# A change to a kernel

A Trainium2 kernel in raw Bass. Each change is traced through the code before it is run; then its result is given, and at the end why.

## The inputs

From the reference program:

~~~python
D_MODEL = 1024
BATCH = 1
SEQ = 512
DEPTH = 2
HEAD_DIM = 64
MIX_WIDTH = D_MODEL
HG_WIDTH = MIX_WIDTH // 4
S5_WIDTH = MIX_WIDTH // 4
ATTN_WIDTH = MIX_WIDTH - HG_WIDTH - S5_WIDTH
HG_HEADS = HG_WIDTH // HEAD_DIM
HG_CHUNK = 16
ATTN_HEADS = ATTN_WIDTH // HEAD_DIM
KV_HEADS = 2
KV_WIDTH = KV_HEADS * HEAD_DIM
Q_BLOCK = 128
ROPE_THETA = 10000.0
GRID_W = 64
S5_CH_PER_GROUP = 16
S5_GROUPS = S5_WIDTH // S5_CH_PER_GROUP
S5_STATE = 64
N_EXPERT_GROUPS = 4
EXPERTS_PER_GROUP = 8
N_EXPERTS = N_EXPERT_GROUPS * EXPERTS_PER_GROUP
TOP_K_IN_GROUP = 2
EXPERT_FF = D_MODEL // 2
MOE_BLOCK = 128
NORM_EPS = 1e-6
IN_SPLITS = (HG_WIDTH, HG_WIDTH, HG_WIDTH, HG_WIDTH, HG_WIDTH, ATTN_WIDTH, KV_WIDTH, KV_WIDTH, S5_WIDTH)
IN_WIDTH = sum(IN_SPLITS)
IN_OFFSETS = tuple(sum(IN_SPLITS[:i + 1]) for i in range(len(IN_SPLITS) - 1))
kernel_name = "hybrid_hgrn2_gqa_s5_hmoe_encoder"
~~~

The reference program's inputs, by name, type and shape:

~~~text
x: float32 [1, 512, 1024]
norm1_g: float32 [2, 1024]
w_in: float32 [2, 1024, 2304]
hgrn_lower_bounds: float32 [2, 2, 256]
hgrn_norm_g: float32 [2, 64]
attn_q_norm_g: float32 [2, 64]
attn_k_norm_g: float32 [2, 64]
s5_a_re: float32 [2, 2, 16, 64]
s5_a_im: float32 [2, 2, 16, 64]
s5_log_dt: float32 [2, 2, 16]
s5_b_re: float32 [2, 2, 16, 64, 16]
s5_b_im: float32 [2, 2, 16, 64, 16]
s5_c_re: float32 [2, 2, 16, 16, 64]
s5_c_im: float32 [2, 2, 16, 16, 64]
s5_d: float32 [2, 256]
s5_w_glu: float32 [2, 256, 256]
s5_b_glu: float32 [2, 256]
w_out: float32 [2, 1024, 1024]
norm2_g: float32 [2, 1024]
router_group_w: float32 [2, 1024, 4]
router_group_b: float32 [2, 4]
router_expert_w: float32 [2, 1024, 32]
router_expert_b: float32 [2, 32]
expert_w_gate: float32 [2, 32, 1024, 512]
expert_w_up: float32 [2, 32, 1024, 512]
expert_w_down: float32 [2, 32, 512, 1024]
final_norm_g: float32 [1024]
~~~

## The kernel

This version passes the check below. Parts that the changes do not touch are left out, as marked.

~~~python
from contextlib import ExitStack
import numpy as np
import concourse.bass as bass
from concourse import mybir
F32 = mybir.dt.float32
I32 = mybir.dt.int32
ALU = mybir.AluOpType
ACT = mybir.ActivationFunctionType
AX = mybir.AxisListType
P = 128
D = 1024
T = 512
L = 2
NB = T // P
KT = D // P
HD = 64
# ... lines 17 to 26 left out
NK = T // SC
NPOW = SC + 1
NE = 32
EG = 4
EPG = NE // EG
FF = 512
FT = FF // P
CAP = 64
GRP = 4
WIN = 96
GC = GRP // 2 * WIN
# ... lines 38 to 45 left out
RW = EG + NE
EPS = 1e-6
SCALE = HD ** -0.5
BIG = 1000.0
NEG = 1.0e30
TWO_PI = 2.0 * np.pi
ROUND = 12582912.0
FAR = 4096.0
def _cols(spec):
    at, out = 0, {}
# ... lines 56 to 65 left out
PACK, PACK_W = _cols([
# ... lines 67 to 71 left out
def trunk(nc, x_in, w_in, w_out, pack, s5p, gains, wg, wu, wd, consts, out):
    ctx = ExitStack()
    with ctx:
# ... lines 75 to 91 left out
        small = sb("small", [P, 64])
# ... lines 93 to 97 left out
        def cst(name):
            a, n = CONST[name]
            return C[:, a:a + n]
# ... lines 101 to 107 left out
        kept = hbuf[:, 0:4096].rearrange("p (b d) -> p b d", b=NB)
        hT = hbuf[:, 4096:8192].rearrange("p (k t) -> p k t", k=KT)
        def tile(buf, at, n=T):
            return buf[:, at:at + n]
        Z = [tile(raw, 512 * i) for i in range(HG)]
# ... lines 113 to 175 left out
        rt = [route[:, 160 * i:160 * i + 160] for i in range(12)]
        rlT = raw[:, 1024:1536]
        pick = raw[:, 0:NB * GC].rearrange("p (b s) -> p b s", b=NB)
        slot_ids = raw[:, 768:768 + GC]
        squares = [raw[:, at:at + D] for at in (2048, 4096, 5120, 6144)]
        second = hbuf[:, 6144:6144 + NB * GC].rearrange("p (b s) -> p b s", b=NB)
# ... lines 182 to 198 left out
        banks = ctx.enter_context(nc.psum_tensor("bank", [P, 8, 512], F32))
        pb = [banks[:, i, :] for i in range(8)]
# ... lines 201 to 210 left out
        mean_sq, rms, rstd = small[:, 36:40], small[:, 44:48], small[:, 40:44]
        def load_w_in(sp, layer, i):
            width = 4096 if i < 4 else 2048
            sp.dma_start(ring[:, i, 0:width], w_in[layer, :, 4096 * i:4096 * i + width]).then_inc(s_win[i], 16)
        names = dict(
# ... lines 216 to 221 left out
            h_k="DVE: k of a head", h_l="ACT: log of the forget gates of a head", h_c="DVE: those summed along chunks",
            h_f="ACT: decay and its inverse of a head", head="DVE: decayed q, k of a head",
            r_sq="ACT: rope squares", r_y="DVE: rope gained tile", r_pe="PE: rope sums",
            r_ln="ACT: rope log mean squares", r_rs="ACT: rope rstd", r_done="DVE: rope tile done",
            ke_t="PE: k_end transposed", ke_e="ACT: k_end^T evacuated", hs_pe="PE: HGRN scores",
            hs_m="DVE: HGRN scores masked", kv="PE: chunk k v of a head",
            kv_e="ACT: chunk k v evacuated, after the decay rows", state="DVE: chunk states",
            ho="PE: HGRN outputs of a pair of heads", ho_s="ACT: HGRN output of a pair, its squares",
            ho_m="PE: HGRN square sums", ho_r="ACT: HGRN logarithms of both pairs, then rstd of each", o_a="DVE: o_a of a pair",
            qk="PE: attention scores", mx="DVE: row maxima",
            ex="ACT: probabilities", pn="DVE: inverse sums of a unit", pt="PE: probabilities transposed",
            pt_e="ACT: transposed probabilities evacuated", pv="PE: attention output of a unit, inverse sums by row",
            pn_e="DVE: inverse sums by row evacuated", o_b="DVE: o_b of a unit", u5="u stored, loaded by chunk, then S5 chunk matrix loaded",
            ang="Pool: S5 angles, denominators",
            bc="Pool: S5 Bt^T, forward Ct, backward Ct, decay rows", tab="Pool: S5 rotations for 32 chunks, then for all",
            kp="PE: S5 kernels of a direction", ke="S5 kernels evacuated", kdiag="DVE: S5 kernel diagonal",
            bt="PE: Bt of a bank", bt_e="ACT: odd banks of Bt evacuated",
            bt_v="DVE: even banks of Bt evacuated",
            xin="PE: S5 chunk inputs of a quarter", xr="DVE: sine, cosine parts of a quarter", xw="PE: sine parts with halves swapped",
            z="DVE: S5 quarters scanned",
            zs="PE: S5 states swapped", xs="DVE: S5 states", y5="PE: S5 outputs", y5_e="ACT: S5 outputs, first half",
# ... lines 243 to 252 stand in the diff
            gu="PE: gate and up", ee="ACT: tanh(gate/2)", ec="DVE: up to tanh(gate/2) read", hid="DVE: hidden rows", ht="PE: hidden transposed", ht_e="DVE: hidden^T evacuated",
            dn="PE: down", ye="ACT: expert rows evacuated", cb="PE: weighted selections turned, rows combined",
            cv="DVE: weighted selections built, those evacuated", moe="DVE: MoE residual, at last the final rows of a block")
        BY_LAYER = ("xp", "xp_e", "gu", "ee", "ec", "hid", "ht", "ht_e", "dn", "ye", "oh", "oc",
# ... lines 257 to 268 stand in the diff
        slot_even = [sem(f"slot{i}") for i in range(3)]
        slot_third = [sem(f"slot{i}") for i in range(6, 9)]
        tenth = [sem("tenth_slot"), sem("eleventh_slot")]
        slots = [slot_even + [sem(f"slot{i}_{j}") for i in range(3, 6)] + slot_third + tenth for j in range(L)]
        y_out = [sem(f"y_rows{i}_stored") for i in range(2)]
        STORED = 16 * LATE // 2
        def of_layer(layer):
            return sems[layer], lambda name: PER_LAYER[name] * layer if name not in BY_LAYER else 0
        def x_ready(engine, layer, b):
            if layer == 0:
                engine.wait_ge(s_x[b], 16)
            else:
                engine.wait_ge(shared["moe"], PER_LAYER["moe"] * (layer - 1) + COMPLETE[b])
# ... lines 282 to 287 left out
        def linker(engine, semaphore, first):
            at = [first]
            def link(ins):
                at[0] += 1
                ins.then_inc(semaphore, 1)
                engine.wait_ge(semaphore, at[0])
# ... lines 294 to 302 left out
        def weights(i):
            width = 512 if i < 4 else 256
# ... lines 305 to 319 left out
        def up_loaded(e, layer):
            mine = [i for i in range(NE) if up_slot(i) == up_slot(e)]
            before = 1 if up_slot(e) == 4 else len(mine) * layer
            return (32 if up_slot(e) == 10 else 16) * (before + mine.index(e) + 1)
        def gate_loaded(e, layer):
            mine = [i for i in range(NE) if gate_slot(i) == gate_slot(e)]
            before = 0 if gate_slot(e) == 3 else len(mine) * layer
            return (32 if gate_slot(e) == 9 else 16) * (before + mine.index(e) + 1)
        def loaded(slot_, e, layer):
            before = (1 if slot_ in (4, 5) else 0) if 3 <= slot_ < 6 else len(range(slot_ // 3, NE, 3)) * layer
# ... lines 330 to 358 left out
        O_BANK, M_BANK = pb[7], (pb[4], pb[5])
        S_BANK, T_BANK, A_BANK = (0, 2), 4, (pb[6], pb[7])
        n_sb = [ring[:, 1, 3584 + P * i:3712 + P * i] for i in range(2)]
        def sync_program(sp, layer):
# ... lines 363 to 383 left out
            sp.wait_ge(s["kdiag"], on("kdiag") + 1)
            for t in range(SC):
                rows = slice(C5 * t, C5 * t + C5)
# ... lines 387 to 407 left out
            sp.dma_start(slot_tile[8], wd[base + 2]).then_inc(slot[8], 16)
            sp.wait_ge(s["y5"], on("y5") + 1)
            sp.dma_start(ring[:, 0, :], wg[base]).then_inc(slot[0], 16)
            sp.dma_start(ring[:, 1, :], wu[base]).then_inc(slot[1], 16)
            sp.dma_start(ring[:, 2, :], wd[base]).then_inc(slot[2], 16)
            sp.dma_start(ring[:, 3, :], wg[layer * NE + 1]).then_inc(slot[3], 16)
            sp.wait_ge(s["o_c"], on("o_c") + 2)
            sp.dma_start(slot_tile[7], wu[base + 2]).then_inc(slot[7], 16)
            sp.wait_ge(s["wo"], on("wo") + 4 * NB)
            sp.dma_start(ring[:, 4, :], wu[base + 1]).then_inc(slot[4], 16)
            sp.dma_start(ring[:, 5, :], wd[base + 1]).then_inc(slot[5], 16)
            sp.dma_start(slot_tile[6], wg[base + 2]).then_inc(slot[6], 16)
# ... lines 420 to 426 stand in the diff
                sp.dma_start(slot_tile[3 * (e % 3) + 2], wd[base + e]).then_inc(slot[3 * (e % 3) + 2], 16)
            for e in range(3, NE):
                sp.wait_ge(s["gu"], e - 2)
                if e + 1 < FOUR_GATES + 3:
                    gate_weights(e + 1)
                elif e >= FOUR_GATES + 3:
                    gate_weights(e)
                if e + 1 < FOUR_UPS + 3:
                    up_weights(e + 1)
                elif e >= FOUR_UPS + 3:
                    up_weights(e)
                if e >= 4:
# ... lines 439 to 451 left out
            sp.wait_ge(s["dest"], on("dest") + 2)
# ... lines 453 to 463 left out
            if layer < L - 1:
                sp.wait_ge(s["dn"], all_done)
                sp.wait_ge(s["moe"], on("moe") + MOE)
# ... lines 467 to 470 left out
        def tensor_program(pe, layer):
            s, on = of_layer(layer)
            slot = slots[layer]
            mm, tr = nc.tensor.matmul, nc.tensor.transpose
            def keep_running(n, bank, to, moving):
                for _ in range(n):
                    mm(pb[bank][:, to], ident, moving, start=True, stop=True)
            def rope(j):
# ... lines 479 to 484 left out
                mm(R_BANK[:, :], cst("head_ones"), rope_sq[j % 2], start=True, stop=True).then_inc(s["r_pe"], 1)
# ... lines 486 to 496 left out
            def group(n):
# ... lines 498 to 522 left out
            def hgrn_scores(hh):
                pe.wait_ge(s["head"], on("head") + hh + 1)
# ... lines 525 to 565 left out
            def scores(u):
                pair, b = divmod(u, NB)
# ... lines 568 to 642 left out
            def projected(n, tiles, bank):
                b, half = divmod(n, 2)
# ... lines 645 to 667 left out
            def bt_turned(q):
# ... lines 669 to 671 left out
                last.then_inc(s["bt"], 1)
            def kernels(way):
                zero_power, i0, Ct = ((SC - 1, 0, Ct_f), (0, 1, Ct_b))[way]
                pe.wait_ge(s["res"], on("res") + way + 1)
# ... lines 676 to 680 left out
                last.then_inc(s["kp"], 1)
# ... lines 682 to 690 left out
            def chunk_inputs(q):
# ... lines 692 to 703 left out
                last.then_inc(s["xin"], 1)
            def sine_parts(q):
                pe.wait_ge(s["xr"], on("xr") + 2 * q + 1)
                mm(X_BANK[q][1][:, :], cst("half_swap"), flat(T2[:, 8 * q:8 * q + 8, :]),
                   start=True, stop=True).then_inc(s["xw"], 1)
# ... lines 709 to 719 left out
            for q in range(4):
                pe.wait_ge(s["z"], on("z") + max(q + 1, 2 + q // 2))
                mm(pb[q][:, :], cst("half_swap"), flat(T2[:, 8 * q:8 * q + 8, :]),
                   start=True, stop=True).then_inc(s["zs"], 1)
            early(4)
            pe.wait_ge(s["u5"], on("u5") + 32 + 16 * SC + 16 * (2 * SC - 1))
            pe.wait_ge(s["xs"], on("xs") + 1)
            for i in range(G5 // 2):
                for part in range(3):
                    for tile_ in range(2):
                        g = i + G5 // 2 * tile_
                        left = (U5[:, g, :], S5[:, g, :], S5[:, G5 + g, :])[part]
# ... lines 732 to 735 left out
            last.then_inc(s["y5"], 1)
            pe.wait_ge(s["y5_e"], on("y5_e") + 1)
            pe.wait_ge(s["y5_v"], on("y5_v") + 1)
            for t in range(SC):
                last = tr(pb[t // 4][:, P * (t % 4):P * (t % 4) + P], Y5[:, t, :, :].rearrange("p g c -> p (g c)"), ident)
            last.then_inc(s["yt"], 1)
            early(5)
            early(6)
            pe.wait_ge(s["z5"], on("z5") + 2)
            for m in range(2):
                for k in range(2):
                    last = mm(pb[m][:, :], pcol("w_glu")[:, 256 * k + P * m:256 * k + P * m + P], yT[k],
                              start=(k == 0), stop=(k == 1))
                last.then_inc(s["glu"], 1)
            early(7)
            pe.wait_ge(s["o_c"], on("o_c") + 2)
            def final(n):
                if n >= 2:
                    pe.wait_ge(s["res"], on("res") + 2 * NB + n - 1)
                projected(n, range(6, KT), pb[n % 2])
            def features(b):
                pe.wait_ge(s["res"], on("res") + 2 * NB + 2 * b + 2)
# ... lines 758 to 766 stand in the diff
                if b == 0:
                    pe.wait_ge(s["lb"], on("lb") + 2)
                for k in range(KT):
                    at = HD * (k % 2)
                    last = mm(pb[3 - b % 2][at:at + HD, P * b:P * b + P], router_w[:, RW * k:RW * k + HD],
                              hT[:, k, P * b:P * b + P], start=(k < 2), stop=(k >= KT - 2))
                last.then_inc(s["rlT"], 1)
            final(0)
            final(1)
            final(2)
            features(0)
            final(3)
            router(0)
            final(4)
            features(1)
            final(5)
            router(1)
# ... lines 784 to 808 stand in the diff
                    for k in range(KT):
                        last = mm(pb[k // 4][:, WIN * (k % 4):WIN * (k % 4) + WIN], x[:, b, P * k:P * k + P],
                                  pick[:, b, 0:WIN], start=(b == 0 and k % 4 == 0),
                                  stop=(b == NB - 1 and k % 4 == 3))
                        if b == NB - 1 and k % 4 == 3:
                            last.then_inc(s["xp"], 1)
            def pick_half(n):
                pe.wait_ge(s["oh"], 2 * NB)
                pe.wait_ge(s["xp_e"], n - 1)
                for i in range(4):
                    k = 4 * (n - 2) + i
                    for b in range(NB):
                        last = mm(pb[n % 2][:, WIN * i:WIN * i + WIN], x[:, b, P * k:P * k + P], pick[:, b, WIN:2 * WIN],
                                  start=(b == 0), stop=(b == NB - 1))
                last.then_inc(s["xp"], 1)
            def pick_part(n):
                group, part = divmod(n, GRP)
                if group == 0:
                    pick_half(n)
                    return
                pe.wait_ge(s["oh"], NB * (group + 2))
# ... lines 830 to 845 left out
            def gate_up(e):
                at = WIN * (e % GRP // 2) + (WIN - CAP) * (e % 2)
# ... lines 848 to 857 left out
            def hidden(e):
# ... lines 859 to 861 left out
                else:
                    pe.wait_ge(s["res"], on("res") + 4 * NB)
# ... lines 864 to 892 left out
            for e in range(NE):
# ... lines 894 to 909 left out
                if e == COUNTED:
                    pe.wait_ge(s["dest"], on("dest") + 2)
# ... lines 912 to 971 left out
        def scalar_program(act, layer):
            s, on = of_layer(layer)
            A = nc.scalar.activation
            link = linker(act, s["act"], on("act"))
            eps = cst("eps")
            def evacuate(n):
# ... lines 978 to 982 left out
                to, of = evac_views(n)
# ... lines 984 to 1002 left out
            def gate_sigmoids():
                act.wait_ge(s["h_e"], on("h_e") + HG)
                for hh in range(HG):
                    ins = A(h_s[hh], Z[hh], ACT.Ln, bias=1.0)
# ... lines 1007 to 1065 left out
            def pair_out(p):
                act.wait_ge(s["ho"], on("ho") + p + 1)
                A(o_rs[p], O_BANK[:, :], ACT.Square)
                A(o_sb[p], O_BANK[:, :], ACT.Copy).then_inc(s["ho_s"], 1)
            def head_rstd():
                for p in range(2):
                    act.wait_ge(s["ho_m"], on("ho_m") + p + 1)
                    ins = A(o_rs[p], M_BANK[p][:, :], ACT.Ln, bias=eps, scale=1.0 / HD)
                ins.then_inc(s["ho_r"], 1)
# ... lines 1075 to 1108 left out
            def probs(u):
                act.wait_ge(s["mx"], on("mx") + u + 1)
                if u >= 2:
                    act.wait_ge(s["pt"], on("pt") + u - 1)
                for i in range(2):
                    ins = A(p_sb[u % 2][:, i, :], pb[S_BANK[u % 2] + i][:, :], ACT.Exp, bias=p_bias[u % 2][:, i:i + 1],
                            accum_out=p_sum[u % 2][:, i:i + 1])
                ins.then_inc(s["ex"], 1)
# ... lines 1117 to 1120 left out
            for u in range(NU):
                act.wait_ge(s["pt"], on("pt") + u + 1)
                if u >= 2:
                    act.wait_ge(s["pv"], on("pv") + u - 1)
                A(pT_sb[u % 2], banks[:, T_BANK:T_BANK + 2, :], ACT.Copy).then_inc(s["pt_e"], 1)
                if u + 2 < NU:
                    probs(u + 2)
            def kernels(way):
                act.wait_ge(s["kp"], on("kp") + way + 1)
                for j in range(4):
                    to = (Kf, Kb)[way][:, j::4, :, :].rearrange("p g i c -> p g (i c)")
                    A(to, pb[6 + way][32 * j:32 * j + C5, :].rearrange("p (g m) -> p g m", g=4),
                      ACT.Copy).then_inc(s["ke"], 1)
            def turned_bank(q):
                act.wait_ge(s["bt"], on("bt") + q + 1)
                A(flat(Bt[:, 4 * q:4 * q + 4, :]), pb[q % 6][:, :], ACT.Copy).then_inc(s["bt_e"], 1)
# ... lines 1137 to 1142 left out
            act.wait_ge(s["y5"], on("y5") + 1)
            A(Y5[:, :, 0:4, :].rearrange("p t g c -> p g t c"),
              pb[4][:, :].rearrange("p (g t c) -> p g t c", g=4, t=SC), ACT.Copy).then_inc(s["y5_e"], 1)
            for i in range(2):
                act.wait_ge(s["ge"], on("ge") + i + 1)
                A(gt[i], gt[i], ACT.Tanh, scale=float(np.sqrt(2.0 / np.pi))).then_inc(s["gx"], 1)
            for i in range(2):
                act.wait_ge(s["glu"], on("glu") + i + 1)
                A(gt[i], pb[i][:, :], ACT.Tanh, scale=1.0, bias=small[:, 56 + i:57 + i]).then_inc(s["gx"], 1)
            A(small[:, 63:64], eps, ACT.Sqrt)
            def square(b):
                act.wait_ge(s["res"], on("res") + 2 * NB + 2 * b + 2)
                return A(squares[b], x[:, b, :], ACT.Square, accum_out=mean_sq[:, b:b + 1])
            def features(b):
                act.wait_ge(s["h2t"], on("h2t") + b + 1)
                A(hT[:, 4:8, P * b:P * b + P], pb[5 + 2 * (b % 2)][:, :].rearrange("p (k t) -> p k t", k=4),
                  ACT.Copy).then_inc(s["h2_a"], 1)
            def router(b):
                act.wait_ge(s["rlT"], on("rlT") + b + 1)
                A(rlT[:, P * b:P * b + P], pb[3 - b % 2][:, P * b:P * b + P], ACT.Copy).then_inc(s["rlT_e"], 1)
            square(0)
            features(0)
            square(1)
            router(0)
            features(1)
# ... lines 1168 to 1181 stand in the diff
                act.wait_ge(s["xp"], n + 1)
                if group >= 2:
                    act.wait_ge(s["gu"], GRP * (group - 1))
                if group == 0:
                    half, at = divmod(part, 2)
                    for i in range(4):
                        k = 4 * at + i
                        ins = A(xT[0][:, k, WIN * half:WIN * half + WIN], pb[n % 2][:, WIN * i:WIN * i + WIN], ACT.Copy,
                                scale=gain2[:, k:k + 1])
                    ins.then_inc(s["xp_e"], 1)
                    return
                for i in range(2):
                    k = 2 * part + i
                    ins = A(xT[group % 2][:, k, :], pb[n % 2][:, GC * i:GC * i + GC], ACT.Copy, scale=gain2[:, k:k + 1])
                ins.then_inc(s["xp_e"], 1)
# ... lines 1197 to 1201 left out
            def rows(e):
# ... lines 1203 to 1206 left out
                A(y_sb[par], pb[5 + par][:, :], ACT.Copy, scale=0.5).then_inc(s["ye"], 1)
# ... lines 1208 to 1210 left out
            for e in range(NE):
# ... lines 1212 to 1218 left out
                if e == NE - 1:
                    act.wait_ge(s["hid"], NE)
                    for j in range(2):
                        i = NB * j + NB - 1
                        A(gate_diag[j], ident, ACT.Copy, scale=gate_w[:, i:i + 1]).then_inc(s["xp_e"], 1)
# ... lines 1224 to 1227 left out
                if e == KEPT_AT:
                    act.wait_ge(s["gu"], KEPT_AT + 1)
                    for b in range(NB):
                        A(kept[:, b, :], x[:, b, :], ACT.Copy, scale=rstd[:, b:b + 1]).then_inc(s["kept"], 1)
                if e == COUNTED:
                    act.wait_ge(s["dest"], on("dest") + 2)
                    n_over = act.value_load(over_i[0:1, NOVER:NOVER + 1], min_val=0, max_val=NOVER)
            with act.If(n_over > 0):
                with act.Fori(0, n_over) as i:
                    act.wait_ge(s["xp"], act.snap(i + NE + 1))
                    act.wait_ge(s["gu"], act.snap(i + NE))
                    for k in range(KT):
                        ins = A(xT[1][:, k, 0:CAP], pb[1][:, CAP * k:CAP * k + CAP], ACT.Copy, scale=gain2[:, k:k + 1])
                    ins.then_inc(s["xp_e"], 1)
# ... lines 1242 to 1246 left out
                    A(y_sb[1], pb[6][:, :], ACT.Copy, scale=0.5).then_inc(s["ye"], 1)
# ... lines 1248 to 1250 left out
        def vector_program(dve, layer):
            s, on = of_layer(layer)
            V = nc.vector
            TS, TT, STT = V.tensor_scalar, V.tensor_tensor, V.scalar_tensor_tensor
            link = linker(dve, s["dve"], on("dve"))
            def evacuate(n):
                dve.wait_ge(s["pe"], on("pe") + n + 1)
                to, of = evac_views(n)
                if 8 <= n < 12:
                    TS(to, of, -69.0, None, ALU.max).then_inc(s["ev_d"], 1)
                else:
                    V.tensor_copy(to, of).then_inc(s["ev_d"], 1)
            dve.wait_ge(s_pack, 16 * layer + 16)
            for n in range(0, KT, 2):
                dve.wait_ge(s["pe"], on("pe") + n + 1)
                TS(hT[:, n, :], pb[n][:, :], pcol("norm1_g")[:, n:n + 1], None, ALU.mult).then_inc(s["ev_d"], 1)
            lb = pcol("lb").rearrange("p (l h) -> p l h", l=L)
            link(TT(lbs[:, 8:12], lb[:, 0, :], lb[:, 1, :], ALU.max))
            for j in range(L):
                ins = TT(lbs[:, 4 * j:4 * j + 4], lb[:, j, :], lbs[:, 8:12], ALU.subtract)
            ins.then_inc(s["lb"], 1)
# ... lines 1272 to 1281 left out
            TT(w_r, w_r, pcol("norm2_g")[:, :, None].broadcast_to([P, KT, RW]), ALU.mult).then_inc(s["lb"], 1)
# ... lines 1283 to 1301 left out
            def gate_sum(hh):
                dve.wait_ge(s["h_l"], on("h_l") + hh + 1)
                dve.wait_ge(s["h_k"], on("h_k") + hh + 1)
                to, of, mask = h_s[hh], h_l[hh], cst("chunk_on")
# ... lines 1306 to 1361 left out
            def states(hh):
# ... lines 1363 to 1370 left out
                for at in range(0, n, SCAN):
# ... lines 1372 to 1374 left out
                    ins = V.tensor_tensor_scan(out=st[HD:P, w][:, ::-1], data0=dec[HD:P, ::-1], data1=kv[HD:P, w][:, ::-1],
# ... lines 1376 to 1404 left out
            def row_max(u):
# ... lines 1406 to 1408 left out
                at = S_BANK[u % 2]
# ... lines 1410 to 1414 left out
            def unit_out(u):
                pair, b = divmod(u, NB)
# ... lines 1417 to 1423 left out
            for u in range(NU):
# ... lines 1425 to 1427 left out
                V.reciprocal(p_inv[u % 2], p_sum[u % 2]).then_inc(s["pn"], 1)
# ... lines 1429 to 1435 left out
            def residual(n, bank, done):
                b, half = divmod(n, 2)
                dve.wait_ge(s["wo"], on("wo") + done)
                xs = x[:, b, 512 * half:512 * half + 512]
                TT(xs, xs, bank[:, :], ALU.add).then_inc(s["res"], 1)
# ... lines 1441 to 1445 left out
            for q in range(0, 8, 2):
                dve.wait_ge(s["bt"], on("bt") + q + 1)
                V.tensor_copy(flat(Bt[:, 4 * q:4 * q + 4, :]), pb[q % 6][:, :]).then_inc(s["bt_v"], 1)
            dve.wait_ge(s["bt"], on("bt") + 8)
            dve.wait_ge(s["kp"], on("kp") + 2)
            dve.wait_ge(s["tab"], on("tab") + 2)
            def rotated(q):
                r = slice(8 * q, 8 * q + 8)
                dve.wait_ge(s["xin"], on("xin") + q + 1)
# ... lines 1455 to 1457 left out
            def scanned(q):
                r = slice(8 * q, 8 * q + 8)
                dve.wait_ge(s["xr"], on("xr") + 2 * q + 2)
                dve.wait_ge(s["xw"], on("xw") + q + 1)
# ... lines 1462 to 1466 left out
                if q == 0:
                    dve.wait_ge(s["ke"], on("ke") + 8)
                    diag_f, diag_b = Kf[:, :, 0, :], Kb[:, :, SC - 1, :]
                    TT(diag_f, diag_f, diag_b, ALU.add).then_inc(s["kdiag"], 1)
# ... lines 1471 to 1484 left out
            for q in range(4):
                r = slice(8 * q, 8 * q + 8)
                dve.wait_ge(s["zs"], on("zs") + q + 1)
                link(TT(T2[:, r, :], pb[q][:, :].rearrange("p (d k) -> p d k", d=8), sinT[:, r, :], ALU.mult))
                to = S5[:, r, 1:NK] if q < 2 else S5[:, r, NK - 2::-1]
                ins = TT(to, T1[:, r, 0:NK - 1], T2[:, r, 0:NK - 1], ALU.subtract)
            ins.then_inc(s["xs"], 1)
            early(4)
            dve.wait_ge(s["y5"], on("y5") + 1)
            V.tensor_copy(Y5[:, :, 4:8, :].rearrange("p t g c -> p g t c"),
                          pb[5][:, :].rearrange("p (g t c) -> p g t c", g=4, t=SC)).then_inc(s["y5_v"], 1)
            dve.wait_ge(s["yt"], on("yt") + 1)
            for m in range(2):
                z, t = yT[m], gt[m]
                for half in range(2):
# ... lines 1500 to 1502 left out
                    ins = STT(out=t3(z), in0=t3(uT[m]), scalar=pcol("s5_d")[:, m:m + 1], in1=y, op0=ALU.mult, op1=ALU.add)
# ... lines 1504 to 1506 left out
                TT(t, t, z, ALU.mult).then_inc(s["ge"], 1)
            dve.wait_ge(s["ge"], on("ge") + 2)
            for m in range(2):
                ins = TS(yT[m], yT[m], 0.25, None, ALU.mult)
            link(ins)
            early(5)
            for m in range(2):
                dve.wait_ge(s["gx"], on("gx") + m + 1)
                STT(out=yT[m], in0=gt[m], scalar=1.0, in1=yT[m], op0=ALU.add, op1=ALU.mult).then_inc(s["z5"], 1)
            early(6)
            for m in range(2):
                z, t = yT[m], gt[m]
                dve.wait_ge(s["gx"], on("gx") + m + 3)
                dve.wait_ge(s["z5"], on("z5") + 2)
                STT(out=uT[m].rearrange("p (k t) -> p t k", t=SC), in0=t.rearrange("p (t k) -> p t k", t=SC), scalar=1.0,
                    in1=z.rearrange("p (t k) -> p t k", t=SC), op0=ALU.add, op1=ALU.mult).then_inc(s["o_c"], 1)
            early(7)
            def features(b):
                dve.wait_ge(s["h2t"], on("h2t") + b + 1)
                V.tensor_copy(hT[:, 0:4, P * b:P * b + P],
                              pb[4 + 2 * (b % 2)][:, :].rearrange("p (k t) -> p k t", k=4)).then_inc(s["h2_d"], 1)
            for n in range(2 * NB):
                residual(n, pb[n % 2], 2 * NB + n + 1)
# ... lines 1530 to 1542 stand in the diff
                return ap[:, :, None].broadcast_to([P, NB, n])
# ... lines 1544 to 1557 stand in the diff
                link(TT(hot, hot, per_block(ids, n), ALU.mult))
                link(V.tensor_reduce(out=first, in_=hot, axis=AX.X, op=ALU.min))
# ... lines 1560 to 1575 stand in the diff
            by_block = lambda ap: ap.rearrange("p (j b) -> p j b", j=2)
            hots, mine = both(4), both(6)
# ... lines 1578 to 1619 stand in the diff
                ids = slot_ids[:, 0:GC]
                for b in range(NB):
                    ins = TS(pick[:, b, :], ids, rel_at[:, b:b + 1], None, ALU.is_equal)
                link(ins)
                for b in range(NB):
                    ins = STT(out=pick[:, b, :], in0=ids, scalar=rel_at[:, NB + b:NB + b + 1], in1=pick[:, b, :],
                              op0=ALU.is_equal, op1=ALU.add)
# ... lines 1627 to 1633 stand in the diff
            link(TT(bump, bump, rows_all, ALU.add))
            link(TS(bump, bump, float(LATE * CAP), None, ALU.min))
            V.tensor_copy(dest_i[:, :], bump).then_inc(s["dest"], 1)
            dve.wait_ge(s["gx2"], on("gx2") + 1)
            link(V.tensor_reduce(out=col[3], in_=g_rel, axis=AX.X, op=ALU.add))
            link(V.reciprocal(col[3], col[3]))
            dve.wait_ge(s["sx"], on("sx") + 1)
            link(TS(col[4], small[:, 32:36], 1.0, None, ALU.add))
            link(V.reciprocal(col[4], col[4]))
            link(TT(gate_w[:, 0:NB], col[4], col[3], ALU.mult))
            link(TT(gate_w[:, NB:2 * NB], gate_w[:, 0:NB], small[:, 32:36], ALU.mult))
            ext, run, base = rt[10][:, 32:64], rt[10][:, 64:96], rt[10][:, 96:128]
            many = route[:, 1760:1760 + NMORE * NE].rearrange("p (e m) -> p e m", m=NMORE)
            beyond = rt[8][:, 0:NE]
            link(TT(beyond, cnt, cap, ALU.subtract))
            link(TT(many, beyond[:, :, None].broadcast_to([P, NE, NMORE]),
                    cst("chunk_end")[:, None, :].broadcast_to([P, NE, NMORE]), ALU.is_gt))
            link(V.tensor_reduce(out=ext, in_=many, axis=AX.X, op=ALU.add))
            link(V.tensor_tensor_scan(out=run, data0=cst("one"), data1=ext, initial=0.0,
# ... lines 1653 to 1670 left out
            V.tensor_copy(over_i[:, NOVER:NOVER + 1], run[:, NE - 1:NE]).then_inc(s["dest"], 1)
            def hidden_of(par, done):
                top, bottom = pb[2 + par][0:CAP, :], pb[2 + par][CAP:P, :]
                STT(out=e_s, in0=e_e, scalar=1.0, in1=top, op0=ALU.add, op1=ALU.mult).then_inc(s["ec"], 1)
# ... lines 1675 to 1686 left out
            def weigh(slots, at):
                for b in range(NB):
                    for j, to in enumerate((weighted, weighted_t)):
                        i = NB * j + b
                        ins = TS(to[:, b, :].rearrange("p (o s) -> p o s", o=2), slots[:, None, :].broadcast_to([P, 2, CAP]),
# ... lines 1692 to 1701 left out
            def gathered_rows(b):
                dve.wait_ge(s_rows[b], 32 * layer + 32)
                for j in range(2):
                    if j:
                        dve.wait_ge(s["moe"], on("moe") + GATHERED[b])
                    i = NB * j + b
                    STT(out=x[:, b, :], in0=gathered[2 * b + j], scalar=gate_w[:, i:i + 1], in1=x[:, b, :],
                        op0=ALU.mult, op1=ALU.add).then_inc(s["moe"], 1)
                dve.wait_ge(s["moe"], on("moe") + GATHERED[b] + 1)
# ... lines 1711 to 1713 left out
            def combined(b):
                dve.wait_ge(s["cb"], b + 3)
                add_block(b).then_inc(s["moe"], 1)
# ... lines 1717 to 1743 left out
            with dve.If(n_over > 0):
                dve.wait_ge(s["moe"], on("moe") + MOE)
                with dve.Fori(0, n_over) as i:
# ... lines 1747 to 1766 left out
                    for b in range(NB):
                        ins = add_block(b)
                    ins.then_inc(s["oc"], 2)
                    dve.wait_ge(s["oc"], dve.snap(i * 4 + 4))
        def pool_program(pool, layer):
            s, on = of_layer(layer)
            G = nc.gpsimd
            TS, TT = G.tensor_scalar, G.tensor_tensor
# ... lines 1775 to 1808 left out
            def turns(n):
# ... lines 1810 to 1817 left out
                ins = TT(sinT[:, :, hi], sinT[:, :, hi], t, ALU.add)
# ... lines 1819 to 1883 left out
            def times(to, dg, i0, n, down_, pr, pi, vr, vi, tmp_):
# ... lines 1885 to 2015 left out
def kernel(**inputs):
# ... lines 2017 to 2021 left out
    head = lambda at, i: np.arange(at + HD * i, at + HD * i + HD)
# ... lines 2023 to 2030 left out
    def put(name, value):
        at, n = PACK[name]
# ... lines 2033 to 2048 left out
    both = lambda v: np.concatenate([v, v], axis=1)
# ... lines 2050 to 2053 left out
    def put5(name, value):
        at, n = S5P[name]
# ... lines 2056 to 2073 left out
~~~

## The check

Each version is built for the chip and then run in the instruction-level simulator with its race detector on. The run must end, and the outputs must be finite and agree with the reference within bounds. A version can fail by a data race, a semaphore race, a deadlock, NaN or inf, wrong values, a read of memory that it has not written, or a refusal by the build. The simulator fills memory that was never written with NaN and refuses most reads of bytes that still belong to an earlier tile.

## Change 1, to the kernel above

~~~diff
--- before.py
+++ after.py
@@ -243,10 +243,10 @@
             y5_v="DVE: S5 outputs, second half", yt="PE: S5 outputs feature-major", ge="DVE: gelu argument", gx="ACT: gelu, then GLU tanh", z5="DVE: gelu",
             glu="PE: GLU products", o_c="DVE: o_c of a tile",
             wo="PE: output projection groups", res="DVE: residual added", rms2="ACT: norm 2 root mean squares",
-            kept="ACT: rows of x times inverse root mean squares kept for overflow blocks", h2t="PE: x^T of a block",
+            kept="ACT: rows of x times inverse root mean squares kept for overflow blocks", h2t="PE: x^T of a block, of the last one in halves",
             h2_d="DVE: x^T of a block, first half evacuated", h2_a="ACT: second half evacuated",
-            rlT="PE: router products of a block", rlT_e="ACT: those evacuated", rl="PE: router products by token", gs="DVE: group logits less maximum", gx2="ACT: group exp",
-            sel="DVE: first expert selected, second, difference of both", sx="ACT: exp of the second's difference", cnt="PE: positions and counts",
+            rlT="PE: router products of a block", rlT_e="ACT: those evacuated", rl="PE: router products of a block by token", gs="DVE: group logits less maximum", gx2="ACT: group exp",
+            sel="DVE: both experts selected, difference of their logits", sx="ACT: exp of the second's difference", cnt="PE: positions and counts",
             dest="DVE: destinations, then weights and overflow blocks", oc="DVE: selection chain",
             oh="DVE: selection matrix of a group of experts",
             xp="PE: two tiles of a group's tokens, feature-major", xp_e="ACT: those evacuated, at last the diagonals of two weights of the last block",
@@ -257,12 +257,12 @@
                     "cb", "cv")
         PER_LAYER = dict(
             u5=400, s5p=16, s5b=16, pe=26, ke_t=4, hs_pe=4, kv=4, r_pe=5, ho=2, qk=16, ho_m=2,
-            pt=16, pv=16, wo=16, bt=8, kp=2, xin=4, xw=4, zs=4, y5=1, yt=1, glu=2, h2t=4, rlT=4, rl=1, cnt=1,
+            pt=16, pv=16, wo=16, bt=8, kp=2, xin=4, xw=4, zs=4, y5=1, yt=1, glu=2, h2t=5, rlT=4, rl=4, cnt=1,
             ev_a=17, prep=3, h_e=4, act=2, h_s=4, sig_e=4, h_l=4, h_f=4, q_copy=8, r_sq=5, ke_e=4,
             kv_e=4, r_ln=5, r_rs=5, ho_s=2, ex=16, ho_r=3, pt_e=16, bt_e=4, ke=8, y5_e=1, gx=4, h2_a=4,
             rlT_e=4, rms2=1, gx2=1, sx=1, ev_d=9, dve=160, lb=3, h_k=4, q_silu=4, h_c=4, head=4, r_y=5, hs_m=4,
             r_done=5, state=4, mx=16, pn=16, o_a=2, pn_e=16, o_b=16, res=16, bt_v=4, xr=8, z=4,
-            kdiag=1, xs=1, y5_v=1, ge=2, z5=2, o_c=2, h2_d=4, kept=4, sel=3, gs=1, dest=2, moe=10, h=4, pool=154,
+            kdiag=1, xs=1, y5_v=1, ge=2, z5=2, o_c=2, h2_d=4, kept=4, sel=2, gs=1, dest=2, moe=10, h=4, pool=154,
             ang=2, tab=2, bc=4)
         shared = {k: sem(f"s_{k}") for k in names if k not in BY_LAYER}
         sems = [{**shared, **{k: sem(f"s_{k}_{j}") for k in BY_LAYER}} for j in range(L)]
@@ -420,7 +420,7 @@
             sp.wait_ge(s["rms2"], on("rms2") + 1)
             sp.wait_ge(s["rlT"], on("rlT") + NB)
             gate_weights(3)
-            sp.wait_ge(s["oh"], 1)
+            sp.wait_ge(s["oh"], NB + 1)
             up_weights(3)
             def down_weights(e):
                 sp.wait_ge(s["dn"], e - 2)
@@ -758,9 +758,15 @@
                 if b >= 2:
                     pe.wait_ge(s["h2_d"], on("h2_d") + b - 1)
                     pe.wait_ge(s["h2_a"], on("h2_a") + b - 1)
-                for k in range(KT):
+                turned_tiles(b, range(KT))
+            def turned_tiles(b, tiles):
+                for k in tiles:
                     last = tr(pb[4 + 2 * (b % 2) + k // 4][:, P * (k % 4):P * (k % 4) + P], x[:, b, P * k:P * k + P], ident)
                 last.then_inc(s["h2t"], 1)
+            def by_token(b):
+                pe.wait_ge(s["rlT_e"], on("rlT_e") + b + 1)
+                mm(pb[0][:, HD * b:HD * b + RW], rlT[:, P * b:P * b + P], cst("fold"),
+                   start=True, stop=True).then_inc(s["rl"], 1)
             def router(b):
                 pe.wait_ge(s["h2_d"], on("h2_d") + b + 1)
                 pe.wait_ge(s["h2_a"], on("h2_a") + b + 1)
@@ -784,25 +790,29 @@
             final(6)
             features(2)
             final(7)
-            features(3)
+            last_block = NB - 1
+            pe.wait_ge(s["res"], on("res") + 2 * NB + 2 * last_block + 1)
+            pe.wait_ge(s["h2_d"], on("h2_d") + last_block - 1)
+            pe.wait_ge(s["h2_a"], on("h2_a") + last_block - 1)
+            turned_tiles(last_block, range(4))
+            by_token(0)
+            by_token(1)
+            pe.wait_ge(s["res"], on("res") + 2 * NB + 2 * last_block + 2)
+            turned_tiles(last_block, range(4, KT))
             router(2)
             router(3)
-            for b in range(NB):
-                pe.wait_ge(s["rlT_e"], on("rlT_e") + b + 1)
-                last = mm(pb[0][:, HD * b:HD * b + RW], rlT[:, P * b:P * b + P], cst("fold"), start=True, stop=True)
-            last.then_inc(s["rl"], 1)
-            keep_running(3, 5, slice(0, T), x[:, 0, 0:T])
-            for j in range(2):
-                pe.wait_ge(s["sel"], on("sel") + j + 1)
-                hot = rt[4 + j][:, 0:NB * NE].rearrange("p (b e) -> p b e", b=NB)
-                width = P if j else P + NE
-                mm(pb[7][:, 0:width], cst("before"), rt[4 + j][:, 0:width], start=(j == 0), stop=False)
-                for c in range(NB):
-                    last = mm(pb[7][:, NE * (c + 1):P + NE].rearrange("p (b e) -> p b e", e=NE), cst("ones"),
-                              hot[:, c, :][:, None, :].broadcast_to([P, NB - c, NE]),
-                              start=False, stop=(j == 1 and c == NB - 1))
+            by_token(2)
+            by_token(3)
+            keep_running(4, 5, slice(0, T), x[:, 0, 0:T])
+            pe.wait_ge(s["sel"], on("sel") + 1)
+            hot = rt[8][:, 0:NB * NE].rearrange("p (b e) -> p b e", b=NB)
+            mm(pb[7][:, 0:P + NE], cst("before"), rt[8][:, 0:P + NE], start=True, stop=False)
+            for c in range(NB):
+                last = mm(pb[7][:, NE * (c + 1):P + NE].rearrange("p (b e) -> p b e", e=NE), cst("ones"),
+                          hot[:, c, :][:, None, :].broadcast_to([P, NB - c, NE]),
+                          start=False, stop=(c == NB - 1))
             last.then_inc(s["cnt"], 1)
-            keep_running(3, 5, slice(0, T), x[:, 0, 0:T])
+            keep_running(2, 5, slice(0, T), x[:, 0, 0:T])
             def pick_block_by_block():
                 for b in range(NB):
                     pe.wait_ge(s["oh"], b + 1)
@@ -1168,14 +1178,15 @@
             square(2)
             router(1)
             features(2)
+            act.wait_ge(s["h2t"], on("h2t") + NB)
+            A(hT[:, 0:4, P * 3:P * 4], pb[6][:, :].rearrange("p (k t) -> p k t", k=4), ACT.Copy).then_inc(s["h2_a"], 1)
             link(square(3))
             A(rms, mean_sq, ACT.Sqrt, bias=eps, scale=1.0 / D).then_inc(s["rms2"], 1)
-            features(3)
             router(2)
             router(3)
             act.wait_ge(s["gs"], on("gs") + 1)
             A(rt[1][:, 0:16], rt[1][:, 0:16], ACT.Exp).then_inc(s["gx2"], 1)
-            act.wait_ge(s["sel"], on("sel") + 3)
+            act.wait_ge(s["sel"], on("sel") + 2)
             A(small[:, 32:36], small[:, 28:32], ACT.Exp).then_inc(s["sx"], 1)
             def picked(n):
                 group, part = divmod(n, GRP)
@@ -1530,13 +1541,17 @@
                 if n in (2, 4, 6):
                     features(n // 2 - 1)
             cap = rt[10][:, 0:NE]
+            dve.wait_ge(s["h2t"], on("h2t") + NB + 1)
+            V.tensor_copy(hT[:, 4:8, P * 3:P * 4], pb[7][:, :].rearrange("p (k t) -> p k t", k=4)).then_inc(s["h2_d"], 1)
             for i in range(GC // CAP):
                 TS(slot_ids[:, CAP * i:CAP * i + CAP], cst("slot_id"), float(CAP * i), None, ALU.add)
-            features(3)
             dve.wait_ge(s["rms2"], on("rms2") + 1)
-            V.memset(rt[4][:, P:P + NE], 0.0)
-            V.memset(cap, float(CAP))
-            link(V.reciprocal(rstd, rms))
+            V.reciprocal(rstd, rms)
+            from_right = rt[11][:, 0:WIN]
+            TS(from_right[:, 0:CAP], cst("slot_id"), -1.0, float(WIN - 1), ALU.mult, ALU.add)
+            TS(from_right[:, CAP:WIN], cst("slot_id")[:, 0:WIN - CAP], -1.0, float(WIN - 1 - CAP), ALU.mult, ALU.add)
+            V.memset(rt[8][:, P:P + NE], 0.0)
+            link(V.memset(cap, float(CAP)))
             def v3(i, n):
                 return rt[i][:, 0:NB * n].rearrange("p (b e) -> p b e", b=NB)
             def bc(ap, n):
@@ -1544,14 +1559,15 @@
             def per_block(ap, n):
                 return ap[:, None, :].broadcast_to([P, NB, n])
             logits = v3(0, RW)
-            dve.wait_ge(s["rl"], on("rl") + 1)
             for b in range(NB):
+                dve.wait_ge(s["rl"], on("rl") + b + 1)
                 ins = STT(out=logits[:, b, :], in0=pb[0][:, HD * b:HD * b + RW], scalar=rstd[:, b:b + 1],
                           in1=pcol("router_b"), op0=ALU.mult, op1=ALU.add)
             link(ins)
             g_log, e_log = logits[:, :, 0:EG], logits[:, :, EG:RW]
-            g_rel, g_hot, e_in, hot1, hot2, e_tmp = v3(1, EG), v3(2, EG), v3(3, NE), v3(4, NE), v3(5, NE), v3(6, NE)
-            e_msk = v3(7, NE)
+            g_rel, g_hot, e_tmp = v3(1, EG), v3(2, EG), v3(6, NE)
+            in_group, left, first8, second8, both8 = (
+                rt[3][:, 32 * i:32 * i + 32].rearrange("p (b e) -> p b e", b=NB) for i in range(5))
             col = [rt[9][:, 4 * i:4 * i + 4] for i in range(10)]
             def first_of(hot, values, top, ids, n, first):
                 link(TT(hot, values, bc(top, n), ALU.is_equal))
@@ -1560,16 +1576,20 @@
                 return TT(hot, per_block(ids, n), bc(first, n), ALU.is_equal)
             link(V.reduce_max(col[0], g_log, AX.X))
             link(first_of(g_hot, g_log, col[0], cst("group_id"), EG, col[9]))
-            link(TS(rt[2][:, 0:NB * EG], rt[2][:, 0:NB * EG], 1.0, NEG, ALU.subtract, ALU.mult))
             grp = lambda ap: ap.rearrange("p b (g e) -> p b g e", g=EG)
-            link(TT(grp(e_in), grp(e_log), g_hot[:, :, :, None].broadcast_to([P, NB, EG, EPG]), ALU.add))
-            link(V.reduce_max(col[1], e_in, AX.X))
-            first_of(hot1, e_in, col[1], cst("expert_id"), NE, col[7]).then_inc(s["sel"], 1)
-            dve.wait_ge(s["sel"], on("sel") + 1)
-            link(STT(out=rt[7][:, 0:NB * NE], in0=rt[4][:, 0:NB * NE], scalar=-2.0 * NEG, in1=rt[3][:, 0:NB * NE],
-                     op0=ALU.mult, op1=ALU.add))
-            link(V.reduce_max(col[2], e_msk, AX.X))
-            first_of(hot2, e_msk, col[2], cst("expert_id"), NE, col[8]).then_inc(s["sel"], 1)
+            chosen = g_hot[:, :, :, None].broadcast_to([P, NB, EG, EPG])
+            every = lambda ap: ap[:, :, None, :].broadcast_to([P, NB, EG, EPG])
+            ids8 = cst("expert_id")[:, 0:EPG]
+            link(TT(grp(e_tmp), grp(e_log), chosen, ALU.mult))
+            link(V.tensor_reduce(out=in_group, in_=e_tmp.rearrange("p b (g e) -> p b e g", g=EG), axis=AX.X, op=ALU.add))
+            link(V.reduce_max(col[1], in_group, AX.X))
+            link(first_of(first8, in_group, col[1], ids8, EPG, col[7]))
+            link(STT(out=left, in0=first8, scalar=-NEG, in1=in_group, op0=ALU.mult, op1=ALU.add))
+            link(V.reduce_max(col[2], left, AX.X))
+            link(first_of(second8, left, col[2], ids8, EPG, col[8]))
+            link(TT(both8, first8, second8, ALU.add))
+            counted = rt[8][:, 0:NB * NE].rearrange("p (b e) -> p b e", b=NB)
+            TT(grp(counted), chosen, every(both8), ALU.mult).then_inc(s["sel"], 1)
             TT(small[:, 28:32], col[2], col[1], ALU.subtract).then_inc(s["sel"], 1)
             TT(g_rel, g_log, bc(col[0], EG), ALU.subtract).then_inc(s["gs"], 1)
             both = lambda i: route[:, 160 * i:160 * i + 320].rearrange("p (j w) -> p j w", j=2)[:, :, 0:NB * NE]
@@ -1578,42 +1598,52 @@
             mine4 = mine.rearrange("p j (b e) -> p j b e", b=NB)
             place, first_row, bump, odd, at_row, shift, way = (rt[9][:, c:c + 8] for c in (20, 28, 40, 48, 56, 64, 72))
             rel_all, rows_all = small[:, 0:2 * NB], rt[9][:, 80:88]
-            dve.wait_ge(s["sel"], on("sel") + 2)
-            TS(first_row, first_row, BIG, None, ALU.add)
+            pos = pb[7][:, 0:NB * NE]
+            cnt = pb[7][:, P:P + NE]
+            per_expert = lambda ap: ap.rearrange("p (b e) -> p b e", b=NB)
+            pair = lambda at: rt[1][:, at:at + 2 * NB].rearrange("p (b e) -> p b e", b=NB)
+            no_room, not_mine, at_pair = pair(32), pair(48), pair(64)
+            dve.wait_ge(s["sel"], on("sel") + 1)
+            TS(not_mine, counted[:, :, 0:2], 0.0, None, ALU.is_equal)
+            for j, choice in enumerate((first8, second8)):
+                TT(rt[4 + j][:, 0:NB * NE].rearrange("p (b g e) -> p b g e", b=NB, g=EG), chosen, every(choice), ALU.mult)
+            group_row = rt[1][:, 80:84]
+            link(TS(group_row, col[9], float(EPG), float(EPG) * BIG + BIG, ALU.mult, ALU.add))
+            link(TT(by_block(first_row), by_block(first_row), group_row[:, None, :].broadcast_to([P, 2, NB]), ALU.add))
+            dve.wait_ge(s["cnt"], on("cnt") + 1)
+            link(TS(cap[:, 1::2], cnt[:, 0::2], float(CAP), -1.0, ALU.min, ALU.mult))
+            link(TS(cap[:, 1::2], cap[:, 1::2], float(WIN), float(CAP), ALU.add, ALU.min))
+            link(TT(no_room, per_expert(pos)[:, :, 0:2], per_block(cap[:, 0:2], 2), ALU.is_ge))
+            link(TT(no_room, no_room, not_mine, ALU.max))
+            link(STT(out=at_pair, in0=no_room, scalar=FAR, in1=per_expert(pos)[:, :, 0:2], op0=ALU.mult, op1=ALU.add))
+            def first_selection(half, ids, of):
+                w = slice(WIN * half, WIN * half + WIN)
+                def both_choices(b):
+                    TS(pick[:, b, w], ids[0], of[0][:, b:b + 1], rstd[:, b:b + 1], ALU.is_equal, ALU.mult)
+                    link(TS(second[:, b, w], ids[1], of[1][:, b:b + 1], rstd[:, b:b + 1], ALU.is_equal, ALU.mult))
+                both_choices(0)
+                for b in range(NB):
+                    if b + 1 < NB:
+                        both_choices(b + 1)
+                    TT(pick[:, b, w], pick[:, b, w], second[:, b, w], ALU.add).then_inc(s["oh"], 1)
+            first_selection(0, (slot_ids[:, 0:WIN], from_right), (at_pair[:, :, 0], at_pair[:, :, 1]))
+            full, held = rt[8][:, 0:NB * NE], rt[3][:, 0:NB * NE]
+            TT(per_expert(full), per_expert(pos), per_block(cap, NE), ALU.is_ge)
             link(TT(mine4, hots.rearrange("p j (b e) -> p j b e", b=NB),
                     cst("odd")[:, None, None, :].broadcast_to([P, 2, NB, NE]), ALU.mult))
+            STT(out=held, in0=full, scalar=FAR, in1=pos, op0=ALU.mult, op1=ALU.add)
             link(V.tensor_reduce(out=by_block(odd), in_=mine4, axis=AX.X, op=ALU.add))
+            link(TT(mine, held[:, None, :].broadcast_to([P, 2, NB * NE]), hots, ALU.mult))
             TS(way, odd, -2.0, 1.0, ALU.mult, ALU.add)
             link(TT(shift, first_row, odd, ALU.add))
             link(TS(at_row, shift, float(WIN // 2), None, ALU.mult))
             link(TT(at_row, at_row, odd, ALU.subtract))
-            link(TS(shift, shift, float(CAP - WIN // 2), None, ALU.mult))
-            dve.wait_ge(s["cnt"], on("cnt") + 1)
-            pos = pb[7][:, 0:NB * NE]
-            cnt = pb[7][:, P:P + NE]
-            full, held = rt[8][:, 0:NB * NE], rt[3][:, 0:NB * NE]
-            per_expert = lambda ap: ap.rearrange("p (b e) -> p b e", b=NB)
-            link(TS(cap[:, 1::2], cnt[:, 0::2], float(CAP), -1.0, ALU.min, ALU.mult))
-            link(TS(cap[:, 1::2], cap[:, 1::2], float(WIN), float(CAP), ALU.add, ALU.min))
-            link(TT(per_expert(full), per_expert(pos), per_block(cap, NE), ALU.is_ge))
-            link(STT(out=held, in0=full, scalar=FAR, in1=pos, op0=ALU.mult, op1=ALU.add))
-            link(TT(mine, held[:, None, :].broadcast_to([P, 2, NB * NE]), hots, ALU.mult))
+            TS(shift, shift, float(CAP - WIN // 2), None, ALU.mult)
             link(V.tensor_reduce(out=by_block(place), in_=mine4, axis=AX.X, op=ALU.add))
             link(TT(rel_all, place, way, ALU.mult))
             link(TT(rel_all, rel_all, at_row, ALU.add))
-            def first_selection():
-                of = small[:, 0:2 * NB]
-                for half in range(2):
-                    w = slice(WIN * half, WIN * half + WIN)
-                    def both_choices(b):
-                        TS(pick[:, b, w], slot_ids[:, w], of[:, b:b + 1], rstd[:, b:b + 1], ALU.is_equal, ALU.mult)
-                        link(TS(second[:, b, w], slot_ids[:, w], of[:, NB + b:NB + b + 1], rstd[:, b:b + 1],
-                                ALU.is_equal, ALU.mult))
-                    both_choices(0)
-                    for b in range(NB):
-                        if b + 1 < NB:
-                            both_choices(b + 1)
-                        TT(pick[:, b, w], pick[:, b, w], second[:, b, w], ALU.add).then_inc(s["oh"], 1)
+            upper = slot_ids[:, WIN:2 * WIN]
+            first_selection(1, (upper, upper), (small[:, 0:NB], small[:, NB:2 * NB]))
             def selection(group):
                 link(TS(rel_at, small[:, 0:2 * NB], -float(GC * group), None, ALU.add))
                 dve.wait_ge(s["xp"], GRP * group)
@@ -1627,7 +1657,6 @@
                 link(ins)
                 for b in range(NB):
                     TS(pick[:, b, :], pick[:, b, :], rstd[:, b:b + 1], None, ALU.mult).then_inc(s["oh"], 1)
-            first_selection()
             TS(bump, place, FAR, 2.0 * FAR, ALU.is_ge, ALU.mult)
             link(TT(rows_all, rel_all, shift, ALU.add))
             TS(rel_late, rows_all, -float(CAP * LATE), None, ALU.add)
~~~

### Trace

1. Hunks in order.
 - Names: comments only.
 - PER_LAYER: `h2t` 4→5, `rl` 1→4, `sel` 3→2. `dve=160`, `act=2` and `h2_d`/`h2_a` stay.
 - sync: `up_weights(3)` waits `oh` NB+1 instead of 1.
 - PE helpers: `turned_tiles`, `by_token` (bank 0, `rl` per block).
 - PE sequence: block 3 transposed in halves (banks 6, 7), `by_token` interleaved, counting done once from `rt[8]` into bank 7.
 - ACT: evacuates bank 6 for block 3, before `square(3)`; `sel` wait 3→2.
 - DVE set-up: bank 7 evacuated, `from_right` in `rt[11]`, memset of `rt[8][:, P:P+NE]`, links rearranged.
 - DVE routing: `rl` waited per block, top-2 over eight columns in `rt[3]`.
 - DVE selection: half 0 from `at_pair`, half 1 as before; links rearranged. The late `first_selection()` call is removed.

2. `h2t` and the halves. `features(0..2)` give 3, `turned_tiles(3, range(4))` gives 4, and tiles 4 to 7 give 5, which matches `h2t=5`. ACT waits `h2t` NB = 4 and reads `pb[6]`. DVE waits 5 and reads `pb[7]`. For b=3 the bank is `4 + 2*1 + k//4`, so 6 then 7: while PE writes bank 7, ACT reads bank 6. Banks 6 and 7 last held block 1; the PE waits `h2_d`, `h2_a` ≥ 2 cover its evacuation. `x` half 0 of block 3 is `residual(6)`, `res` 2NB+7, which is `2 * NB + 2 * last_block + 1`. This part is ordered.

3. `h2_d` and `h2_a` each still total 4: three `features` plus one new copy. `router(3)` waits 4 on both, so both halves of `hT` are present although the engines swapped halves.

4. Does `by_token(0)` overwrite bank 0 while `residual(6)` still reads `pb[0]`? PE has waited `res` 2NB+7, the increment of `residual(6)`. `final(7)` uses bank 1. Closed for that reader.

5. Now the new reader of bank 0. DVE runs, for b = 0..3, `dve.wait_ge(s["rl"], on("rl") + b + 1)` and then `in0=pb[0][:, HD * b:HD * b + RW]`. PE writes `pb[0][:, HD * b:HD * b + RW]` in `by_token(b)`, waiting only for `rlT_e` b+1. Before the change a single increment followed all four products. Trip b=0: DVE needs `rl` ≥ 1, `h2t` 5 and `rms2`. `by_token(2)` is issued after the `h2t` 5 transposes and after `rlT_e` 3, and ACT's `router(2)` follows the `rms2` increment. So none of DVE's waits covers `by_token(2)`, and no PE wait covers DVE's read of block 0. Trip b=2: `rl` 3 releases the read while `by_token(3)` waits only on ACT. Bank 0, all four quadrants, is read by DVE and written by PE with nothing between them. The columns differ (0..35 against 128..163), but the Trainium skill's PSUM page says that two engines in one bank and quadrant collide whatever the columns, and asks for guarding by bank. This is a bank conflict. The neighbouring `pb[3 - b % 2]` of `router`, which alternates banks although its columns already differ, keeps that rule.

6. `dve` count. `linker(dve, s["dve"], on("dve"))` starts at 160·layer and each `link` increments and waits for an exact running count, so the links of layer 0 should number 160. Count the difference in the printed diff.
 - Set-up: `link(reciprocal)` out, `link(memset cap)` in: 0.
 - Routing: old links outside `first_of` after `g_hot` are TS, TT, reduce, STT, reduce = 5. New ones are TT, tensor_reduce, reduce_max, first8, STT, reduce_max, second8, both8 = 8. The calls of `first_of` stay three. Difference +3.
 - Selection: old are mine4, odd, shift, at_row, at_row, shift, cap, cap, full, held, mine, place, rel_all, rel_all = 14, plus 8 in `first_selection` = 22. New are group_row, first_row, cap, cap, no_room, no_room, at_pair = 7, then 4, then mine4, odd, mine, shift, at_row, at_row, place, rel_all, rel_all = 9, then 4: 24. Difference +2.
 Total +5, with `dve=160` untouched.

7. Can 160 still be right? Other links of the layer lie in omitted lines, but the diff does not alter them. Had the old count been below 160, layer 1's first link would have waited for a value never reached, and the earlier version ended. So the old count was 160, if its links were sound, and the new one is 165.

8. Consequence in layer 1: the semaphore stands at 165. The first link, `link(TT(lbs[:, 8:12], ...))` or an earlier one, waits for 161, which is already met. The next `TT(lbs[:, 4 * j:...], lb[:, j, :], lbs[:, 8:12], ...)` reads `lbs[:, 8:12]` with no effective wait on its producer. Each later link runs five behind, so a linked DVE read-after-write of layer 1 is unordered up to five links back unless another wait covers it. The Trainium skill's VectorE page says the drain does not make a same-engine read after write safe without a semaphore. No hang follows, since the count is ahead.

9. Remaining semaphores. `sel`: `counted` gives 1, the difference gives 2; PE waits 1, ACT waits 2, total 2. `rl`: four. `oh`: 4 in half 0 and 4 in half 1, so `oh` 2·NB of `pick_half` still holds, and sync's NB+1 means half 0 is done and half 1 begun.

10. New buffers. `first8`, `second8` live in `rt[3]` columns 64..127; `held` overwrites `rt[3][:, 0:128]` only after `rt[4]`, `rt[5]` are built and several links have passed. `full` overwrites `rt[8]` after `cnt`, when PE has read it. `group_row` in `rt[1]` 80..83 misses ACT's columns 0..15. `held` reads `full` across `link(mine4)`. In layer 0 these are ordered.

11. Values: `in_group` multiplies by the one-hot group and sums over g; `left` subtracts NEG at the first choice. Both are finite and selective; `at_pair` adds FAR where the expert is not owned or is full. No fault shows here.

12. Weighing. The unguarded PE write and DVE read of bank 0 is met in layer 0; the stale `dve` base unguards DVE chains in layer 1 on every schedule. Both are unordered accesses to the same memory, not a hang and not a wait met by competing engines. If the bank conflict is not raised, the layer 1 chain is. The forecast is a data race.

Verdict before the run: it fails with a data race (chance of passing: 5 in 100).

### Result

The version failed with a data race.

~~~text
PsumBankConflict: PSUM bank conflict (core 0): DVE READ(bank) and the earlier PE WRITE(bank) both use PSUM bank 0, partitions 0-31, and nothing orders them: the earlier instruction is PE instruction #1037 and engine DVE is only synchronized with PE instructions through #1020.
Prior Instruction I-1878 :  PE Matmult wait:S[s_rlT_e]>=3 out=[dt.float32@bank_set+128:[[4096, 128], [1, 36]]] in=[dt.float32@consts_and_pack_sb_set+2624:[[3904, 128], [1, 36]], dt.float32@raw_qd_set+1280:[[11264, 128], [1, 128]]] start_tensor_calc=True stop_tensor_calc=True tile_size=(128, 128) tile_position=(0, 0)  update:S[s_rl]++1
Current Instruction I-8663 : DVE TensorScalarPtr wait:S[s_rl]>=1 out=[dt.float32@raw_qd_set+1536:[[11264, 128], [1, 36]]] in=[dt.float32@bank_set:[[4096, 128], [1, 36]], dt.float32@small_set+40:[[64, 128], [1, 1]], dt.float32@consts_and_pack_sb_set+2897:[[3904, 128], [1, 36]]] op0=AluOpType.mult reverse0=False op1=AluOpType.add reverse1=False apply_transpose=False is_tensor_scalar_addr=False is_scalar_tensor_tensor=True is_tensor_tensor_scan=False negate_second_output=False 
~~~

## Trying a fix

Step 5 holds: PE #1037 is `by_token(2)`, writing bank 0 at column 128 after `rlT_e` 3, while DVE reads block 0 on `rl` 1, knowing PE only through #1020. DVE must await all four products. Step 6's five extra links need `dve=165`.

~~~diff
--- before.py
+++ after.py
@@ -261,5 +261,5 @@
             ev_a=17, prep=3, h_e=4, act=2, h_s=4, sig_e=4, h_l=4, h_f=4, q_copy=8, r_sq=5, ke_e=4,
             kv_e=4, r_ln=5, r_rs=5, ho_s=2, ex=16, ho_r=3, pt_e=16, bt_e=4, ke=8, y5_e=1, gx=4, h2_a=4,
-            rlT_e=4, rms2=1, gx2=1, sx=1, ev_d=9, dve=160, lb=3, h_k=4, q_silu=4, h_c=4, head=4, r_y=5, hs_m=4,
+            rlT_e=4, rms2=1, gx2=1, sx=1, ev_d=9, dve=165, lb=3, h_k=4, q_silu=4, h_c=4, head=4, r_y=5, hs_m=4,
             r_done=5, state=4, mx=16, pn=16, o_a=2, pn_e=16, o_b=16, res=16, bt_v=4, xr=8, z=4,
             kdiag=1, xs=1, y5_v=1, ge=2, z5=2, o_c=2, h2_d=4, kept=4, sel=2, gs=1, dest=2, moe=10, h=4, pool=154,
@@ -1560,6 +1560,6 @@
                 return ap[:, None, :].broadcast_to([P, NB, n])
             logits = v3(0, RW)
+            dve.wait_ge(s["rl"], on("rl") + NB)
             for b in range(NB):
-                dve.wait_ge(s["rl"], on("rl") + b + 1)
                 ins = STT(out=logits[:, b, :], in0=pb[0][:, HD * b:HD * b + RW], scalar=rstd[:, b:b + 1],
                           in1=pcol("router_b"), op0=ALU.mult, op1=ALU.add)
~~~

With `rl` at its full four, every `by_token` write to bank 0 ends before DVE's first read, and PE needs nothing from that read to get there, so no cycle forms. A base of 165 matches the links recounted from the diff. The risks are a miscount, which would stop or unguard layer 1, and a left-out use of `rt[11]` or bank 7. Both look small. Chance of passing: 85 in 100.

The patched version passed the check.

The run confirms that the two edits together pass; neither was tested alone, and the patched version was not run on a chip. The wait for all four `rl` increments cures the conflict, since a read of bank 0 must not meet a later write there. It gives up DVE's start on block 0 before `by_token(3)` is done; a second bank for some blocks would keep part of that. The early transposes and products stay.

## Why change 1 failed

The rule is the message's, and the Trainium skill's PSUM page agrees: a TensorE write and a VectorE read in one bank and quadrant collide even at disjoint columns, with error 1004 and mostly wrong reads. Before the change, the single `rl` increment after all four products kept every write of the group ahead of DVE's first read. A chip would be harmed whenever the two overlap in time (not run).

The trace in hindsight. The forecast was right. Step 5 decided it: its trip b=0 names the very pair, `by_token(2)` against DVE's read of block 0. The recount of step 6 holds: routing 5 to 8, selection 22 to 24, so +5. The pass with `dve=165` agrees with it and with step 7's inferred old total of 160, which rested on left-out links: too high a base would leave layer 1 waiting for a count never reached. The second fault of steps 7 and 8 is therefore absent from the patched version; its effect in layer 1 was not seen, because the bank conflict stopped the check first.

To carry over. When one completion increment for a group of matmuls is split into one per matmul, check that no later matmul of the group can write the PSUM bank and quadrant that the released reader is reading while it reads, whatever the columns. When linked instructions are added or removed, recount the per-layer total that the next layer starts from.
